# A change to a kernel

A Trainium2 kernel in raw Bass. Each change is traced through the code before it is run; then its result is given, and at the end why.

## The inputs

From the reference program:

~~~python
D_MODEL = 2048
BATCH = 1
SEQ = 512
DEPTH = 1
DEC_BATCH = 8
DEC_SEQ = 8
PAST_LEN = 1024
PAGE_SIZE = 128
MIX_WIDTH = D_MODEL
GLA_WIDTH = MIX_WIDTH // 2
SWA_WIDTH = MIX_WIDTH - GLA_WIDTH
GLA_HEADS = 4
GLA_DK = (GLA_WIDTH // 2) // GLA_HEADS
GLA_DV = GLA_WIDTH // GLA_HEADS
GLA_GATE_RANK = 16
GLA_TAU = 16.0
GLA_CHUNK = 64
SWA_HEAD_DIM = 64
SWA_HEADS = SWA_WIDTH // SWA_HEAD_DIM
SWA_KV_HEADS = 2
SWA_GROUP = SWA_HEADS // SWA_KV_HEADS
WINDOW = 128
SWA_BLOCK = WINDOW
ROPE_THETA = 10000.0
PEER_N_KEYS = 128
PEER_EXPERTS = PEER_N_KEYS * PEER_N_KEYS
PEER_HEADS = 8
PEER_QDIM = 128
PEER_HALF = PEER_QDIM // 2
PEER_TOPK = 16
PEER_TOKEN_BLOCK = 128
EPS = 1e-6
NEG_INF = -1e30
PROJ_SPLITS = (GLA_HEADS * GLA_DK,
               GLA_HEADS * GLA_DK,
               GLA_WIDTH,
               GLA_WIDTH,
               GLA_GATE_RANK,
               SWA_WIDTH,
               SWA_KV_HEADS * SWA_HEAD_DIM,
               SWA_KV_HEADS * SWA_HEAD_DIM)
def setup_inputs(seed: int = 0) -> dict:
    key = jax.random.key(seed)
    ks = jax.random.split(key, 20)
    f = jnp.float32
    n = lambda i, shape, scale: jax.random.normal(ks[i], shape, f) * scale
    win_c = min(WINDOW, PAST_LEN)
    return {
        'x_prompt': n(0, (BATCH, SEQ, D_MODEL), 1.0),
        'x_sample': n(1, (DEC_BATCH, DEC_SEQ, D_MODEL), 1.0),
        'state_gla': n(2, (DEPTH, DEC_BATCH, GLA_HEADS, GLA_DK, GLA_DV), 0.5),
        'cache_win_k': n(3, (DEPTH, DEC_BATCH, win_c, SWA_KV_HEADS, SWA_HEAD_DIM), 1.0),
        'cache_win_v': n(4, (DEPTH, DEC_BATCH, win_c, SWA_KV_HEADS, SWA_HEAD_DIM), 1.0),
        'g_attn': 1.0 + n(5, (DEPTH, D_MODEL), 0.02),
        'w_in': n(6, (DEPTH, D_MODEL, PROJ_WIDTH), D_MODEL ** -0.5),
        'w_gate_up': n(7, (DEPTH, GLA_GATE_RANK, GLA_HEADS * GLA_DK), GLA_GATE_RANK ** -0.5),
        'b_gate': n(8, (DEPTH, GLA_HEADS * GLA_DK), 0.1),
        'g_gla_out': 1.0 + n(9, (DEPTH, GLA_DV), 0.02),
        'attn_sinks': n(10, (DEPTH, SWA_HEADS), 0.5),
        'w_out': n(11, (DEPTH, MIX_WIDTH, D_MODEL), MIX_WIDTH ** -0.5),
        'g_ffn': 1.0 + n(12, (DEPTH, D_MODEL), 0.02),
        'w_peer_q': n(13, (DEPTH, D_MODEL, PEER_HEADS * PEER_QDIM), D_MODEL ** -0.5),
        'peer_sub_keys': n(14, (DEPTH, PEER_HEADS, 2, PEER_N_KEYS, PEER_HALF), PEER_HALF ** -0.5),
        'peer_u': n(15, (DEPTH, PEER_EXPERTS, D_MODEL), D_MODEL ** -0.5),
        'peer_v': n(16, (DEPTH, PEER_EXPERTS, D_MODEL), PEER_HEADS ** -0.5),
        'g_final': 1.0 + n(17, (D_MODEL,), 0.02),
    }
def setup_inputs(seed=0):
    import zlib
    import numpy as np
    out = dict(_drawn_inputs(seed))
    spreads = {}
    factors = {'g_gla_out': 3.362, 'attn_sinks': 7.112, 'g_final': 7.967, 'g_ffn': 3.727}
    for name, (base, spread) in spreads.items():
        noise = np.random.default_rng([zlib.crc32(name.encode()), seed]).standard_normal(out[name].shape)
        drawn = base * np.exp(spread * noise) if base else spread * noise
        out[name] = __import__('jax').numpy.asarray(drawn.astype(out[name].dtype))
    for name, factor in factors.items():
        out[name] = (out[name] * factor).astype(out[name].dtype)
    return out
~~~

## The kernel

This version passes the check below. Parts that the changes do not touch are left out, as marked.

~~~python
from contextlib import ExitStack
import concourse.bass as bass
from concourse import mybir
ALU = mybir.AluOpType
ACT = mybir.ActivationFunctionType
AX_X = mybir.AxisListType.X
F32 = mybir.dt.float32
F32R = mybir.dt.float32r
U32 = mybir.dt.uint32
P = 128
D = 2048
KC = D // P
SEQ = 512
DEC_BATCH, DEC_SEQ = 8, 8
SAMPLES = DEC_BATCH * DEC_SEQ
TOKENS = SEQ + SAMPLES
PROMPT_TILES = SEQ // P
TILES = 5
STRIDE = (TOKENS - P) // (TILES - 1)
W_IN_SLICES = 14
HALF = TOKENS // 2
HI, LO = 0, 1
PASSES = ((HI, HI), (HI, LO), (LO, HI))
# ... lines 24 to 26 left out
GLA_CHUNK = 64
SWA_HEADS, HD, KV = 16, 64, 2
PAIRS = SWA_HEADS // 2
WINDOW = 128
EPS = 1e-6
GA0 = 0
Q0 = GA0 + GATE_RANK
K0 = Q0 + GLA_HEADS * DK
V0 = K0 + GLA_HEADS * DK
R0 = V0 + GLA_HEADS * DV
SQ0 = R0 + GLA_HEADS * DV
SK0 = SQ0 + SWA_HEADS * HD
SV0 = SK0 + KV * HD
PROJ = SV0 + KV * HD
N_KEYS = 128
PHEADS = 8
TOPK = 16
SEL = PHEADS * TOPK
NEG = -3.0e38
class Chip:
    pass
def stage(nc):
    ctx = ExitStack()
    sems = []
    def clear():
        nc.clear_and_free_semaphores(sems)
        nc.all_engine_barrier()
    ctx.callback(clear)
    def sb(name, shape, dt=F32):
        return ctx.enter_context(nc.sbuf_tensor(name, shape, dt))
    def sem(name):
# ... lines 58 to 190 stand in the diff
        rounded, split = sem(name + "_rounded"), sem(name + "_split")
# ... lines 192 to 197 stand in the diff
                if more:
# ... lines 199 to 205 stand in the diff
                for t in range(TILES):
                    rows = P if t == TILES - 1 else STRIDE
                    pool.wait_ge(moved, n * TILES + (TILES + t + 1))
# ... lines 209 to 231 stand in the diff
                                  ALU.subtract).then_inc(split, 1)
            def move(n, s, more):
                if more:
                    lo(n + 1, 1 - s)
                for t in range(TILES):
# ... lines 237 to 253 stand in the diff
        raw, w = [slot[0] for slot in slots], [[slot[1 + part] for slot in slots] for part in (HI, LO)]
        h_t = sb("mq_h_t", [P, KC, TOKENS])
        normed = sb("mq_normed", [P, 2, 4, HALF])
        square = sb("mq_square", [P, 2, HALF])
        squares = sb("mq_squares", [P, TOKENS])
        scale = sb("mq_scale", [P, TOKENS])
        ones = sb("mq_ones", [P, P])
        raw_here = [sem(f"mq_raw_here{s}") for s in range(2)]
        x_here = [sem(f"mq_x_here{g}") for g in range(4)]
        rounded, split, summed, moved = (sem("mq_" + x) for x in ("rounded", "split", "summed", "moved"))
        squared, tallied, cleared, whole = (sem("mq_" + x) for x in ("squared", "tallied", "cleared", "whole"))
        meaned, rooted, inverted, scaled = (sem("mq_" + x) for x in ("meaned", "rooted", "inverted", "scaled"))
        hi_ready, lo_ready, h_stored = (sem("mq_" + x) for x in ("hi_ready", "lo_ready", "h_stored"))
        block = ctx.enter_context(nc.Block())
        merges = [(half, n) for half in range(2) for n in range(KC)]
        queries = [(half, h) for half in range(2) for h in range(PHEADS)]
        steps = len(merges) + len(queries)
        group_of = {KC * (half + 1) + 1 + g: (half, g) for half in range(2) for g in range(4)}
        def columns(half):
            return slice(half * HALF, (half + 1) * HALF)
        def group(g):
            return slice(4 * g, 4 * g + 4)
        @block.sync
        def _(sp):
            for t in range(steps):
                if t >= 2:
                    sp.wait_ge(split, t - 1)
                src = c.d.w_out[t % KC] if t < len(merges) else c.d.w_peer_q[(t - len(merges)) % PHEADS]
                sp.dma_start(raw[t % 2][:, :, :], src).then_inc(raw_here[t % 2], 16)
                if t < 4:
                    sp.dma_start(h_t[:, group(t), :], c.d.x_t[:, group(t), :]).then_inc(x_here[t], 16)
        @block.gpsimd
        def _(pool):
            pool.wait_ge(cleared, 2)
            for t, (half, n) in enumerate(merges):
# ... lines 289 to 291 left out
                pool.tensor_tensor(squares[:, columns(half)], squares[:, columns(half)], square[:, t % 2, :], ALU.add).then_inc(tallied, 1)
                if half == 1:
                    pool.dma_start(c.d.h_t[:, n, :], h_t[:, n, :]).then_inc(h_stored, 16)
            pool.wait_ge(h_stored, 16 * KC)
        @block.scalar
        def _(act):
            def hi(t):
                act.wait_ge(raw_here[t % 2], 16 * (t // 2 + 1))
                if t >= 2:
                    act.wait_ge(summed, t - 1)
                act.activation(w[HI][t % 2][:, :, :], raw[t % 2][:, :, :], ACT.Copy).then_inc(rounded, 1)
            hi(0)
            for t in range(steps):
                if t + 1 < steps:
                    hi(t + 1)
                if t < len(merges):
                    half, n = merges[t]
                    act.wait_ge(moved, t + 1)
                    if t >= 2:
                        act.wait_ge(tallied, t - 1)
                    act.activation(square[:, t % 2, :], h_t[:, n, columns(half)], ACT.Square).then_inc(squared, 1)
                if t in (KC, 2 * KC):
                    half = t // KC - 1
                    act.wait_ge(meaned, half + 1)
                    act.activation(scale[:, columns(half)], scale[:, columns(half)], ACT.Sqrt).then_inc(rooted, 1)
                if t in group_of:
                    half, g = group_of[t]
                    act.wait_ge(scaled, 4 * half + g + 1)
                    act.activation(c.act[HI][:, group(g), columns(half)], normed[:, g % 2], ACT.Copy).then_inc(hi_ready, 1)
        @block.vector
        def _(dve):
            def lo(t):
                dve.wait_ge(rounded, t + 1)
                dve.tensor_tensor(w[LO][t % 2][:, :, :], raw[t % 2][:, :, :], w[HI][t % 2][:, :, :].bitcast(F32), ALU.subtract).then_inc(split, 1)
            def act_lo(half, g):
                dve.wait_ge(hi_ready, 4 * half + g + 1)
                at = slice(None), group(g), columns(half)
                dve.tensor_tensor(c.act[LO][at], normed[:, g % 2], c.act[HI][at].bitcast(F32), ALU.subtract).then_inc(lo_ready, 1)
            dve.memset(squares[:, :], 0.0).then_inc(cleared, 1)
            dve.memset(ones[:, :], 1.0).then_inc(cleared, 1)
            lo(0)
            for t in range(steps):
                if t + 1 < steps:
                    lo(t + 1)
                dve.wait_ge(summed, t + 1)
                bank = c.bank[:, t % 4, 0:HALF]
                if t < len(merges):
                    half, n = merges[t]
                    dve.wait_ge(x_here[n // 4], 16)
                    dve.tensor_tensor(h_t[:, n, columns(half)], bank, h_t[:, n, columns(half)], ALU.add).then_inc(moved, 1)
                else:
                    half, h = queries[t - len(merges)]
                    dve.tensor_copy(c.query_t[:, h, columns(half)], bank).then_inc(moved, 1)
                if t in (KC, 2 * KC):
                    half = t // KC - 1
                    dve.wait_ge(whole, half + 1)
                    dve.tensor_scalar(scale[:, columns(half)], c.bank[:, 4 + half, 0:HALF], 1.0 / D, EPS, ALU.mult, ALU.add).then_inc(meaned, 1)
                    dve.wait_ge(rooted, half + 1)
                    dve.reciprocal(scale[:, columns(half)], scale[:, columns(half)]).then_inc(inverted, 1)
                    dve.wait_ge(inverted, half + 1)
                if t - 1 in group_of:
                    act_lo(*group_of[t - 1])
                if t in group_of:
# ... lines 355 to 362 left out
                    last.then_inc(scaled, 1)
        @block.tensor
        def _(pe):
            pe.wait_ge(cleared, 2)
            for t in range(steps):
                half = merges[t][0] if t < len(merges) else queries[t - len(merges)][0]
                pe.wait_ge(split, t + 1)
                if t >= 4:
                    pe.wait_ge(moved, t - 3)
                if t >= len(merges):
                    pe.wait_ge(lo_ready, 4 * (half + 1))
                product(pe, c.bank[:, t % 4, 0:HALF], lambda part, k: w[part][t % 2][:, k, :],
                        lambda part, k: c.act[part][:, k, columns(half)]).then_inc(summed, 1)
# ... lines 376 to 379 left out
def attend(nc, c, kind):
# ... lines 381 to 383 left out
    CL = GLA_CHUNK if prompt else DEC_SEQ
    NC = T // CL
    NB = SWA_HEADS if prompt else DEC_BATCH
# ... lines 387 to 389 left out
    def sb(name, shape, dt=F32):
        return sb_(kind + "_" + name, shape, dt)
    def sem(name, n=1):
        s = sem_(kind + "_" + name)
        per[id(s)] = n
        return s
    with ctx:
# ... lines 397 to 449 left out
        const_here = sem("const_here")
# ... lines 451 to 470 left out
        exped, sink_exped, totalled, inverted = sem("exped", NB), sem("sink_exped"), sem("totalled"), sem("inverted")
# ... lines 472 to 474 left out
        kept, stored = sem("kept", 3), sem("stored")
# ... lines 476 to 481 left out
        def wait(eng, s, i, n=None):
            eng.wait_ge(s, i * per[id(s)] + (per[id(s)] if n is None else n))
        def end_turn(eng, i):
            for s in (gla_heads_ready, swa_heads_ready, kept, state_ready):
                wait(eng, s, i)
                eng.sem_inc(c.held, 1)
# ... lines 488 to 494 left out
        def tokens(i):
            return bass.ds(i * P, P) if prompt else slice(SEQ, TOKENS)
        consts = [(tri, c.d.tri[kind]), (suf, c.d.suf[kind]), (ind, c.d.ind[kind]), (inside, c.d.inside[kind]),
# ... lines 498 to 508 left out
        P_BANK = 4 if prompt else 3
# ... lines 510 to 514 left out
        def move_probs(eng, i, n):
            wait(eng, p_turned, i, n + 1)
            src = c.bank[:, P_BANK + n % 4, :].rearrange("p (a b q) -> p a b q", a=2, b=2)
            if not prompt:
                nc.scalar.activation(probs_t[:, 2 * n:2 * n + 2, :], src[:, :, 0, :], ACT.Copy)
                nc.scalar.activation(probs_old_t[:, 2 * n:2 * n + 2, :], src[0:DEC_SEQ, :, 1, :], ACT.Copy).then_inc(p_ready[n % 2], 1)
            elif n % 2:
                nc.vector.tensor_copy(probs_t[:, 2 * n:2 * n + 2, :, :], src).then_inc(p_ready[1], 1)
            else:
                nc.scalar.activation(probs_t[:, 2 * n:2 * n + 2, :, :], src, ACT.Copy).then_inc(p_ready[0], 1)
# ... lines 525 to 541 left out
        def _(sp):
            def load(t, dst, src, here, first, end):
                at = bass.ds(t * P, P) if prompt else slice(SEQ, TOKENS)
                sp.sem_inc(c.held, 1)
                sp.dma_start(dst[0:T, first:end], src[at, first:end]).then_inc(here, 16)
# ... lines 547 to 567 left out
            else:
                sp.wait_ge(const_here, all_consts)
# ... lines 570 to 572 left out
                for dst, src in ((k_old, ck), (v_old, cv)):
                    sp.dma_start(dst[:], src[:, 0:DEC_SEQ, :].rearrange("b t f -> t b f")).then_inc(old_here, 16)
# ... lines 575 to 582 left out
            else:
# ... lines 584 to 586 left out
                for b in range(NB):
                    rows = slice(b * DEC_SEQ, (b + 1) * DEC_SEQ)
# ... lines 589 to 599 left out
        def _(pool):
# ... lines 601 to 639 left out
            def turn(i, more):
                if more:
                    wait(pool, q_turned, i)
                    wait(pool, k_turned, i)
                    pool.sem_inc(c.held, 1)
                    rope(i + 1)
                weigh_swa(i)
                weigh_gla(i)
                wait(pool, mixed, i)
                wait(pool, sv_here, i)
                pool.sem_inc(c.held, 1)
                pool.tensor_copy(v_before[:, :], cur[:, SV0:SV0 + KV * HD]).then_inc(kept, 1)
                pool.tensor_copy(k_t[:, :, 0:WINDOW], k_t[:, :, WINDOW:KW]).then_inc(kept, 1)
                pool.tensor_copy(mask[:, :], mask_all[:, :]).then_inc(kept, 1)
                end_turn(pool, i)
# ... lines 655 to 663 left out
        def _(act):
# ... lines 665 to 697 left out
            def queries(i):
                wait(act, q_turned, i)
                if prompt:
                    for n in range(2):
                        act.activation(q_t[:, 4 * n:4 * n + 4, :], c.bank[:, n, :].rearrange("p (k t) -> p k t", k=4), ACT.Copy,
                                       scale=HD ** -0.5).then_inc(q_t_ready, 1)
                else:
                    act.activation(q_t[:, :, :].rearrange("p k t -> p (k t)").rearrange("p (b k t) -> p k b t", b=NB, k=PAIRS),
                                   b0.rearrange("p (k b t) -> p k b t", b=NB, k=PAIRS), ACT.Copy,
                                   scale=HD ** -0.5).then_inc(q_t_ready, 1)
# ... lines 708 to 892 left out
        def _(pe):
# ... lines 894 to 902 left out
            def linear_attention(i):
# ... lines 904 to 920 left out
                if prompt:
                    for n, bank in ((0, 4), (1, 0)):
                        rows = slice(n * CL, (n + 1) * CL)
# ... lines 924 to 957 left out
            def scores_of_keys(i):
# ... lines 959 to 966 left out
                if prompt:
# ... lines 968 to 973 left out
                    for h in range(SWA_HEADS):
# ... lines 975 to 977 left out
                        rows = slice(par * HD, (par + 1) * HD)
# ... lines 979 to 982 left out
                else:
# ... lines 984 to 997 left out
                    for b in range(NB):
                        n = b // 2
                        wait(pe, k_t_ready, i, b + 1)
                        for g in range(KV):
                            for par in range(2):
                                rows = slice(par * HD, (par + 1) * HD)
# ... lines 1004 to 1009 left out
            def turn_probs(i):
                for n in range(NB // 2):
# ... lines 1012 to 1016 left out
                    for a in range(2):
                        for half in range(2):
                            dst = c.bank[:, P_BANK + n % 4, (2 * a + half) * P:(2 * a + half + 1) * P]
# ... lines 1020 to 1073 left out
FETCH = 8
# ... lines 1075 to 1077 left out
STEP = 8
# ... lines 1079 to 1084 left out
def route(nc, c, raw, u):
    ctx, sb, sem = stage(nc)
    HP = 2 * PHEADS
    with ctx:
# ... lines 1089 to 1097 left out
        first = sb("rt_first", [P, 2, STEP, N_KEYS])
# ... lines 1099 to 1114 left out
        raw = raw + [sb("rt_raw", [P, KC, P])]
        const_here, query_ready, scored, score_ready = sem("rt_const"), sem("rt_query_ready"), sem("rt_scored"), sem("rt_score_ready")
        found, shifted, exped = sem("rt_found"), sem("rt_shifted"), sem("rt_exped")
        compared, summed, gated, tallied = (
            sem("rt_" + x) for x in ("compared", "summed", "gated", "tallied"))
        turned, moved, tabled, token_ready = (sem("rt_" + x) for x in ("turned", "moved", "tabled", "token_ready"))
        keyed = sem("rt_keyed")
        raw_here, hot_stored = [[sem(f"rt_{x}{s}") for s in range(n)] for x, n in (("raw_here", 3), ("hot_stored", 2))]
# ... lines 1123 to 1130 left out
        def rows(begin, end, row):
# ... lines 1132 to 1145 left out
        def _(sp):
            def load(g, m, row):
                sp.sem_inc(c.held, 1)
                sp.dma_start(raw[m % 3][:, :, :], c.d.u_t[bass.ds(row, 1)].rearrange("a p k e -> (a p) k e")).then_inc(raw_here[m % 3], 16)
# ... lines 1150 to 1253 left out
        def _(dve):
# ... lines 1255 to 1353 left out
            def turn(i):
                if i < TILES - 1:
                    pick_keys(i + 1)
                gather(i)
                if i < TILES - 1:
                    pick_sums(i + 1)
                if i < SPARSE_TILES:
                    addresses(i)
                else:
                    keep(i - SPARSE_TILES)
# ... lines 1364 to 1388 left out
        def _(pe):
            def scores(i):
                pe.wait_ge(query_ready, i + 1)
                pe.wait_ge(score_ready, i + 1)
                for h in range(PHEADS):
                    for half in range(2):
                        rows = slice(64 * half, 64 * half + 64)
# ... lines 1396 to 1450 left out
def experts(nc, c, raw_u, u, total):
    ctx, sb, sem = stage(nc)
    with ctx:
# ... lines 1454 to 1458 left out
        at = sb("at", [P, 2, 2 * FETCH], U32)
# ... lines 1460 to 1476 left out
        def _(sp):
# ... lines 1478 to 1484 left out
            def load_gates(n):
                sp.sem_inc(c.held, 1)
                sp.dma_start(gates[:, :, :, :].rearrange("j g i t -> j g (i t)"),
                             c.d.gates[:, :, bass.ds(n, 2), :].rearrange("g j i t -> j g (i t)")).then_inc(g_here, 16)
# ... lines 1489 to 1505 left out
            def turn(b, last):
                for q in range(ROWS):
                    if q % 2 and not (last >= 1 and q == 3) and last < 2:
                        sp.wait_ge(weighed, b * ROWS + (q + 5))
                        load_gates(b * ROWS + (q + 5))
                    if not (last == 2 and q >= 1):
                        sp.wait_ge(v_split, b * ROWS + (q + 2))
                        load_v(b + (q + 3) // ROWS, (q + 3) % ROWS, (q + 3) % 2)
                    if not last:
                        sp.wait_ge(u_split, b * ROWS + (q + 7))
                        load_u(b * ROWS + (q + 8), q % 2)
# ... lines 1517 to 1525 left out
        def _(pool):
            def fetch_row(b, s, k):
                pool.wait_ge(taken, b * FETCH + (k + 1))
                pool.sem_inc(c.held, 1)
                pool.indirect_dma_start(fetched[:, k % 2, :], None, c.d.v,
                                        bass.IndirectOffsetOnAxis(ap=at[:, s, k:k + 1], axis=0)).then_inc(fetched_here[k % 2], 16)
            def fetch_hot(s, k):
                pool.indirect_dma_start(hot_s[:, k:k + 1], None, row_elements,
                                        bass.IndirectOffsetOnAxis(ap=at[:, s, FETCH + k:FETCH + k + 1], axis=0)).then_inc(hot_s_here, 16)
            def turn(b, s, more):
                pool.wait_ge(coef_s_ready, b + 1)
                pool.sem_inc(c.held, 1)
                width = 2 * FETCH if more else FETCH
                pool.tensor_copy(at[:, s, 0:width].unsqueeze(1), c.table[:, bass.ds(b + 1, 1), 0:width]).then_inc(at_ready, 1)
                pool.wait_ge(at_ready, b + 2)
                pool.sem_inc(c.held, 1)
                for k in range(FETCH):
                    fetch_row(b, s, k)
                    if more:
                        if k == 0:
                            pool.wait_ge(coef_s_ready, b + 2)
                            pool.sem_inc(c.held, 1)
                        fetch_hot(s, k)
# ... lines 1549 to 1556 left out
            pool.dma_start(c.d.proj[0:P, 0:D], total[:, :]).then_inc(total_stored, 16)
# ... lines 1558 to 1564 left out
        def _(act):
            def u_hi(n, s, uses):
                act.wait_ge(u_here[s], uses)
                act.wait_ge(dotted, n + 1)
                act.activation(u[HI][s][:, :, :], raw_u[s][:, :, :], ACT.Copy).then_inc(u_rounded, 1)
            def v_hi(n, s, uses):
                act.wait_ge(v_here[s], uses)
                act.wait_ge(mixed, n * CHUNKS)
                act.activation(v_slot(HI, s), raw_v[:, s].rearrange("e r (a d) -> e (r a) d", d=SPARSE), ACT.Copy).then_inc(v_rounded, 1)
# ... lines 1574 to 1576 left out
            def coef_hi(b):
                act.wait_ge(weighed, b * ROWS + ROWS)
                act.wait_ge(mixed, b * (ROWS * CHUNKS) + CHUNKS)
                act.activation(coef[HI][:, :, :], hot[:, :, :], ACT.Copy).then_inc(coef_rounded, 1)
# ... lines 1581 to 1585 left out
            act.activation(v_slot(HI, 0), raw_v[:, 0].rearrange("e r (a d) -> e (r a) d", d=SPARSE), ACT.Copy).then_inc(v_rounded, 1)
            coef_hi(0)
            def turn(b, last):
                for q in range(ROWS):
                    if last < 2:
                        if q == 0:
                            act.wait_ge(coef_split, b + 1)
                        gelu(b * ROWS + (q + 4), q)
                    if not (last == 2 and q == 3):
                        v_hi(b * ROWS + (q + 1), (q + 1) % 2, b * 32 + (16 * ((q + 1) // 2) + 16))
                    if not (last == 2 or (last == 1 and q >= 2)):
                        u_hi(b * ROWS + (q + 6), q % 2, b * 32 + 16 * ((q + 6) // 2))
                if last < 2:
                    coef_hi(b + 1)
# ... lines 1600 to 1604 left out
        def _(dve):
            def u_lo(n, s):
                dve.wait_ge(u_rounded, n + 1)
                dve.tensor_tensor(u[LO][s][:, :, :], raw_u[s][:, :, :], u[HI][s][:, :, :].bitcast(F32), ALU.subtract).then_inc(u_split, 1)
            def v_lo(n, s):
                dve.wait_ge(v_rounded, n + 1)
                dve.tensor_tensor(v_slot(LO, s), raw_v[:, s].rearrange("e r (a d) -> e (r a) d", d=SPARSE),
                                  v_slot(HI, s).bitcast(F32), ALU.subtract).then_inc(v_split, 1)
# ... lines 1613 to 1617 left out
            def coef_lo(b):
                dve.wait_ge(coef_rounded, b + 1)
                dve.tensor_tensor(coef[LO][:, :, :], hot[:, :, :], coef[HI][:, :, :].bitcast(F32), ALU.subtract).then_inc(coef_split, 1)
            def coefs_of_slots(b):
# ... lines 1622 to 1624 left out
                dve.tensor_tensor(coef_s[:, :].unsqueeze(1), hot_s[:, :].unsqueeze(1), c.gate_s[:, bass.ds(b, 1), :], ALU.mult).then_inc(coef_s_ready, 1)
# ... lines 1626 to 1652 left out
            def turn(b, last):
                coefs_of_slots(b)
                for q in range(ROWS):
                    if last < 2:
                        weigh(b * ROWS + (q + 4), q, b * 32 + (16 * (q // 2) + 48))
                    take(b, 2 * q)
                    add(b, q, 0)
                    add(b, q, 1)
                    if not (last == 2 and q == 3):
                        v_lo(b * ROWS + (q + 1), (q + 1) % 2)
                    add(b, q, 2)
                    if not (last == 2 or (last == 1 and q >= 2)):
                        u_lo(b * ROWS + (q + 6), q % 2)
                    add(b, q, 3)
                    if q == 3 and last < 2:
                        coef_lo(b + 1)
                    take(b, 2 * q + 1)
# ... lines 1670 to 1679 left out
        def _(pe):
            def dots(n, s, reused=True):
# ... lines 1682 to 1684 left out
                product(pe, c.bank[:, s, 0:DENSE], lambda part, k: u[part][s][:, k, :],
                        lambda part, k: c.act[part][:, k, SPARSE:TOKENS]).then_inc(dotted, 1)
# ... lines 1687 to 1695 left out
            def turn(b, last):
                pe.wait_ge(coef_split, b + 1)
                for q in range(ROWS):
                    outputs(b, q)
                    if not (last == 2 or (last == 1 and q >= 3)):
                        dots(b * ROWS + (q + 5), (q + 1) % 2)
# ... lines 1702 to 1707 left out
def finish(nc, c, h, total):
    ctx, sb, sem = stage(nc)
    with ctx:
# ... lines 1711 to 1713 left out
        gain = sb("fi_gain", [P, D])
        stat = sb("fi_stat", [P, TILES, 4])
        gain_here, total_here, added, turned, completed = (
            sem("fi_" + s) for s in ("gain_here", "total_here", "added", "turned", "completed"))
        stored = [sem(f"fi_stored{s}") for s in range(2)]
        summed, meaned, rooted, inverted, scaled = (sem("fi_" + s) for s in ("summed", "meaned", "rooted", "inverted", "scaled"))
        h_here = [sem(f"fi_h_here{i}") for i in range(TILES)]
        block = ctx.enter_context(nc.Block())
# ... lines 1722 to 1729 left out
        def _(sp):
            for i in range(2, TILES):
                sp.dma_start(h[i], c.d.h_t[:, :, FINISH_TILES[i]:FINISH_TILES[i] + P]).then_inc(h_here[i], 16)
            for i, at in enumerate(FINISH_TILES):
                sp.wait_ge(scaled, i + 1)
                skip = P - SAMPLES if at == TOKENS - P else 0
                sp.dma_start(c.d.y[at + skip:at + P, :], out[skip:P, i % 2, :]).then_inc(stored[i % 2], 16)
            for s in range(2):
                sp.wait_ge(stored[s], 16 * ((TILES + 1 - s) // 2))
        @block.scalar
        def _(act):
            act.dma_start(gain[:, :], c.d.g_final).then_inc(gain_here, 16)
            act.dma_start(first_total[:, :], c.d.proj[0:P, 0:D]).then_inc(total_here, 16)
            for i, at in enumerate(FINISH_TILES):
                if at in totals:
                    act.wait_ge(completed, i - dense_before(i) + 1)
                else:
                    act.wait_ge(turned, i + 1)
                act.activation(h[i].rearrange("p (b k) t -> p b (k t)", b=4), sums(i), ACT.Square,
                               accum_out=stat[:, i, 0:1]).then_inc(summed, 1)
                act.wait_ge(meaned, i + 1)
                act.activation(stat[:, i, 2:3], stat[:, i, 1:2], ACT.Sqrt).then_inc(rooted, 1)
        @block.vector
        def _(dve):
            def add(i):
                at = FINISH_TILES[i]
                if at in totals:
                    if at == 0:
                        dve.wait_ge(total_here, 16)
                    dve.wait_ge(turned, i + 1)
# ... lines 1760 to 1765 left out
            for i in range(TILES):
                if i + 1 < TILES:
# ... lines 1768 to 1770 left out
                dve.wait_ge(summed, i + 1)
                dve.tensor_scalar(stat[:, i, 1:2], stat[:, i, 0:1], 1.0 / D, EPS, ALU.mult, ALU.add).then_inc(meaned, 1)
                dve.wait_ge(rooted, i + 1)
                dve.reciprocal(stat[:, i, 3:4], stat[:, i, 2:3]).then_inc(inverted, 1)
                dve.wait_ge(inverted, i + 1)
                if i >= 2:
                    dve.wait_ge(stored[i % 2], 16 * (i // 2))
                dve.scalar_tensor_tensor(out=out[:, i % 2, :].rearrange("p (b n) -> p b n", b=4), in0=sums(i), scalar=stat[:, i, 3:4],
                                         in1=gain[:, :].rearrange("p (b n) -> p b n", b=4),
                                         op0=ALU.mult, op1=ALU.mult).then_inc(scaled, 1)
        @block.tensor
        def _(pe):
            for i, at in enumerate(FINISH_TILES):
                if at not in totals:
                    pe.wait_ge(added, dense_before(i) + 1)
                elif i >= 2:
                    pe.wait_ge(h_here[i], 16)
                if i >= 2:
                    pe.wait_ge(scaled, i - 1)
                for n in range(KC):
                    last = pe.transpose(c.bank[:, 4 * (i % 2) + n // 4, n % 4 * P:(n % 4 + 1) * P], h[i][:, n, :], c.ident[:, :])
                last.then_inc(turned, 1)
def build(nc, d):
    c = Chip()
    c.d = d
    with ExitStack() as ctx:
        c.bank = ctx.enter_context(nc.psum_tensor("bank", [P, 8, 512], F32))
        c.act = [ctx.enter_context(nc.sbuf_tensor(name, [P, KC, TOKENS], F32R)) for name in ("act_hi", "act_lo")]
        c.ident = ctx.enter_context(nc.sbuf_tensor("ident", [P, P], F32))
        c.g_attn = ctx.enter_context(nc.sbuf_tensor("g_attn", [P, KC], F32))
        c.g_ffn = ctx.enter_context(nc.sbuf_tensor("g_ffn", [P, KC], F32))
        c.held = ctx.enter_context(nc.semaphore("held"))
        c.table = ctx.enter_context(nc.sbuf_tensor("table", [P, SPARSE_TILES * BATCHES + 1, 2 * FETCH], U32))
        c.gate_s = ctx.enter_context(nc.sbuf_tensor("gate_s", [P, SPARSE_TILES * BATCHES, FETCH], F32))
# ... lines 1805 to 1812 stand in the diff
                  for part, dt in (("raw", F32), ("hi", F32R), ("lo", F32R))] for name in ("first", "other")]
        raw, u = [slot[0] for slot in slots], [[slot[1 + part] for slot in slots] for part in (HI, LO)]
        with ExitStack() as routing:
            c.query_t = routing.enter_context(nc.sbuf_tensor("query_t", [P, PHEADS, TOKENS], F32))
            merge_and_query(nc, c, slots)
            c.picks_t = routing.enter_context(nc.sbuf_tensor("picks_t", [P, 3, DENSE], F32))
            route(nc, c, raw, u)
        c.y_t = ctx.enter_context(nc.sbuf_tensor("y_t", [P, KC, DENSE], F32))
        total = ctx.enter_context(nc.sbuf_tensor("total", [P, D], F32))
        experts(nc, c, raw, u, total)
        finish(nc, c, raw, total)
def _chunk_arrays(T, CL):
    import numpy as np
    s, t = np.arange(T)[:, None], np.arange(T)[None, :]
    same = s // CL == t // CL
    one = lambda m: np.ascontiguousarray(m.astype(np.float32))
    inside = one(same & (s <= t))
    own = one(s // CL == np.arange(T // CL)[None, :])
    return inside / np.float32(TAU), one(same & (s > t)) / np.float32(TAU), own / np.float32(TAU), inside, own
def _trig():
    import math
    import numpy as np
    half = HD // 2
    inv = np.exp(np.float32(-math.log(10000.0)) * np.arange(half, dtype=np.float32) * np.float32(2.0 / HD)).astype(np.float32)
    pos = np.concatenate([np.arange(SEQ), 1024 + np.arange(SAMPLES) % DEC_SEQ]).astype(np.float32)
    ang = (pos[:, None] * inv[None, :]).astype(np.float32)
    return np.concatenate([np.cos(ang), np.sin(ang)], axis=1)
def _masks():
    import numpy as np
    masked = np.float32(-1e30)
    q, s = np.arange(P)[:, None], np.arange(2 * WINDOW)[None, :]
    later = np.where((s > q) & (s <= q + WINDOW), np.float32(0), masked)
    first = np.where(s >= WINDOW, later, masked)
    t, j = np.arange(P)[:, None] % DEC_SEQ, np.arange(DEC_SEQ + WINDOW)[None, :]
    sample = np.where((j > t) & (j <= t + WINDOW), np.float32(0), masked)
    return first.astype(np.float32), later.astype(np.float32), sample.astype(np.float32)
def kernel(**inputs):
# ... lines 1850 to 1855 left out
    x = np.concatenate([a["x_prompt"].reshape(SEQ, D), a["x_sample"].reshape(SAMPLES, D)])
    w = a["w_in"][0]
    ga = 2 * GLA_HEADS * DK + 2 * GLA_HEADS * DV
    w = np.concatenate([w[:, ga:ga + GATE_RANK], w[:, :ga], w[:, ga + GATE_RANK:]], axis=1)
    def slices(m, n):
        return put(m.reshape(KC, P, m.shape[1] // n, n).transpose(2, 1, 0, 3))
    def rows(v):
        return put(np.broadcast_to(v.reshape(1, -1), (P, v.size)))
    tri_p, suf_p, ind_p, inside_p, _ = _chunk_arrays(P, GLA_CHUNK)
    tri_s, suf_s, ind_s, inside_s, own = _chunk_arrays(SAMPLES, DEC_SEQ)
    first, later, sample = _masks()
    sinks = a["attn_sinks"][0]
    by_row = sinks.reshape(KV, PAIRS // KV, 2).transpose(0, 2, 1).reshape(-1)
    arrays = {
        "x": x, "x_t": x.T.reshape(KC, P, TOKENS).transpose(1, 0, 2),
        "w_in": slices(w, PROJ // W_IN_SLICES),
        "w_out": slices(a["w_out"][0], P),
        "w_peer_q": slices(a["w_peer_q"][0], P),
        "g_attn": put(a["g_attn"][0].reshape(KC, P).T), "g_ffn": put(a["g_ffn"][0].reshape(KC, P).T),
        "g_out": rows(a["g_gla_out"][0]), "g_final": rows(a["g_final"]),
        "gate_w": np.concatenate([a["w_gate_up"][0], a["b_gate"]], axis=0),
        "sinks_prompt": rows(sinks), "sinks_sample": put(np.repeat(by_row, DEC_SEQ).reshape(P, 1)),
# ... lines 1878 to 1881 left out
        "u_t": put(a["peer_u"][0].reshape(N_KEYS, P, KC, P).transpose(0, 3, 2, 1)),
# ... lines 1883 to 1886 left out
        "mask_prompt": first, "mask_later": later, "mask_sample": sample,
        "rank16": rows(np.arange(TOPK, dtype=np.float32)), "number": rows(np.arange(N_KEYS, dtype=np.float32)),
    }
    arrays = {k: put(v) for k, v in arrays.items()}
    outs = {
        "y": (TOKENS, D),
# ... lines 1893 to 1896 left out
    scratch = {"proj": (TOKENS, PROJ), "h_t": (P, KC, TOKENS), "gates": (GROUPS, N_KEYS, N_KEYS, GROUP), "hot": (AHEAD, P, TOKENS)}
    nc = bacc.Bacc("TRN2", target_bir_lowering=False, num_devices=1)
    d = types.SimpleNamespace()
    for k, v in arrays.items():
        vars(d)[k] = nc.dram_tensor("in_" + k, v.shape, mybir.dt.from_np(v.dtype), kind="ExternalInput").ap()
    for k, shape in outs.items():
        vars(d)[k] = nc.dram_tensor("out_" + k, shape, F32, kind="ExternalOutput").ap()
    for k, shape in scratch.items():
# ... lines 1905 to 1920 left out
~~~

## The check

Each version is built for the chip and then run in the instruction-level simulator with its race detector on. The run must end, and the outputs must be finite and agree with the reference within bounds. A version can fail by a data race, a semaphore race, a deadlock, NaN or inf, wrong values, a read of memory that it has not written, or a refusal by the build. The simulator fills memory that was never written with NaN and refuses most reads of bytes that still belong to an earlier tile.

## Change 1, to the kernel above

~~~diff
--- before.py
+++ after.py
@@ -58,133 +58,153 @@
         sems.append(nc.alloc_semaphore(name))
         return sems[-1]
     return ctx, sb, sem
-def each_tile(eng, turn):
-    with eng.Fori(0, TILES // 2) as i:
-        for s in range(2):
-            turn(i * 2 + s, s, True)
-    turn(TILES - 1, 0, False)
-def in_pairs(eng, count, step):
-    with eng.Fori(0, count // 2 - 1) as i:
-        for s in range(2):
-            step(i * 2 + s, s, True)
-    for s in range(2):
-        step(count - 2 + s, s, s == 0)
 def product(pe, out, stationary, moving):
     for k in range(KC):
         for n, (a, b) in enumerate(PASSES):
             last = pe.matmul(out, stationary(a, k), moving(b, k), start=(k == 0 and n == 0),
                              stop=(k == KC - 1 and n == len(PASSES) - 1))
     return last
-def norm_transpose(nc, c, name, src, gain, weights, first):
+def norm_and_first_slice(nc, c, src, gain, weights, first, next_raw, dst):
     ctx, sb, sem = stage(nc)
     with ctx:
-        rows = sb(name + "_rows", [P, 2, D])
-        square = sb(name + "_square", [P, D])
-        scaled = sb(name + "_scaled", [P, D])
-        gained = sb(name + "_gained", [P, KC, P])
-        stat = sb(name + "_stat", [P, 2, 4])
-        loaded = [sem(f"{name}_loaded{s}") for s in range(2)]
-        summed, meaned, rooted, inverted = (sem(name + "_" + s) for s in ("summed", "meaned", "rooted", "inverted"))
+        cols = weights.shape[3]
+        rows = sb("norm1_rows", [P, 2, D])
+        square = sb("norm1_square", [P, D])
+        scaled = sb("norm1_scaled", [P, D])
+        gained = sb("norm1_gained", [P, KC, P])
+        stat = sb("norm1_stat", [P, 2, 4])
+        out = sb("norm1_out", [P, 2, cols])
+        loaded = [sem(f"norm1_loaded{s}") for s in range(2)]
+        summed, meaned, rooted, inverted = (sem("norm1_" + s) for s in ("summed", "meaned", "rooted", "inverted"))
         scaled_ready, turned, moved, rounded, split = (
-            sem(name + "_" + s) for s in ("scaled_ready", "turned", "moved", "rounded", "split"))
-        first_here, first_rounded, first_split = (sem(name + "_first_" + s) for s in ("here", "rounded", "split"))
-        const_here = sem(name + "_const_here")
+            sem("norm1_" + s) for s in ("scaled_ready", "turned", "moved", "rounded", "split"))
+        first_here, first_rounded, first_split, next_here = (
+            sem("norm1_" + s) for s in ("first_here", "first_rounded", "first_split", "next_here"))
+        const_here, projected, out_ready = (sem("norm1_" + s) for s in ("const_here", "projected", "out_ready"))
+        stored = [sem(f"norm1_stored{s}") for s in range(2)]
         consts = [(c.ident, c.d.ident), (c.g_attn, c.d.g_attn), (c.g_ffn, c.d.g_ffn)]
         block = ctx.enter_context(nc.Block())
         raw, hi, lo = first
+        def part(k):
+            return slice(None), slice(4 * k, 4 * k + 4), slice(None)
+        def tokens(i):
+            return slice(i * STRIDE, i * STRIDE + P)
+        def width(i):
+            return P if i == TILES - 1 else STRIDE
         @block.gpsimd
         def _(pool):
             pool.wait_ge(loaded[0], 16)
-            pool.sem_inc(c.held, 1)
             pool.dma_start(raw[:, :, :], weights[0]).then_inc(first_here, 16)
-            with pool.Fori(0, TILES - 1) as i:
-                pool.wait_ge(first_rounded, i + 1)
-                pool.sem_inc(c.held, 1)
-                at = slice(None), bass.ds(i * 4, 4), slice(None)
-                pool.tensor_tensor(lo[at], raw[at], hi[at].bitcast(F32), ALU.subtract).then_inc(first_split, 1)
+            for k in range(4):
+                pool.wait_ge(first_rounded, k + 1)
+                pool.tensor_tensor(lo[part(k)], raw[part(k)], hi[part(k)].bitcast(F32), ALU.subtract).then_inc(first_split, 1)
+            for i in range(TILES):
+                pool.wait_ge(out_ready, i + 1)
+                pool.dma_start(dst[i * STRIDE:i * STRIDE + width(i), 0:cols], out[0:width(i), i % 2, :]).then_inc(stored[i % 2], 16)
+            for s in range(2):
+                pool.wait_ge(stored[s], 16 * ((TILES + 1 - s) // 2))
         @block.sync
         def _(sp):
-            def load(i, s, more):
-                sp.wait_ge(scaled_ready, i + 1)
-                sp.sem_inc(c.held, 1)
-                sp.dma_start(rows[:, s, :], src[bass.ds(i * STRIDE, P), :]).then_inc(loaded[s], 16)
-            each_tile(sp, load)
+            for i in range(TILES):
+                if i >= 2:
+                    sp.wait_ge(scaled_ready, i - 1)
+                sp.dma_start(rows[:, i % 2, :], src[tokens(i), :]).then_inc(loaded[i % 2], 16)
+            sp.dma_start(next_raw[:, :, :], weights[1]).then_inc(next_here, 16)
+            sp.wait_ge(next_here, 16)
         @block.scalar
         def _(act):
-            def root(i, s):
-                act.wait_ge(loaded[s], i * 8 + 8 * (2 - s))
+            def root(i):
+                s = i % 2
+                act.wait_ge(loaded[s], 16 * (i // 2 + 1))
                 act.activation(square[:, :], rows[:, s, :], ACT.Square, accum_out=stat[:, s, 0:1]).then_inc(summed, 1)
                 act.wait_ge(meaned, i + 1)
                 act.activation(stat[:, s, 2:3], stat[:, s, 1:2], ACT.Sqrt).then_inc(rooted, 1)
-            def turn(i, s, more):
-                if more:
-                    root(i + 1, 1 - s)
+            for to, from_dram in consts:
+                act.dma_start(to[:], from_dram).then_inc(const_here, 16)
+            root(0)
+            for i in range(TILES):
+                if i + 1 < TILES:
+                    root(i + 1)
                 for k in range(4):
-                    act.wait_ge(moved, i * 4 + (k + 5))
-                    act.wait_ge(split, i * 4 + (k + 1))
-                    act.sem_inc(c.held, 1)
-                    act.activation(c.act[HI][:, 4 * k:4 * k + 4, bass.ds(i * STRIDE, P)], gained[:, 4 * k:4 * k + 4, :],
-                                   ACT.Copy).then_inc(rounded, 1)
-                if more:
-                    at = slice(None), bass.ds(i * 4, 4), slice(None)
+                    act.wait_ge(moved, i * 4 + (k + 1))
+                    act.activation(c.act[HI][:, 4 * k:4 * k + 4, tokens(i)], gained[:, 4 * k:4 * k + 4, :], ACT.Copy).then_inc(rounded, 1)
+                if i < 2:
                     act.wait_ge(first_here, 16)
-                    act.sem_inc(c.held, 1)
-                    act.activation(hi[at], raw[at], ACT.Copy).then_inc(first_rounded, 1)
-            for dst, from_dram in consts:
-                act.dma_start(dst[:], from_dram).then_inc(const_here, 16)
-            root(0, 0)
-            each_tile(act, turn)
+                    for k in range(2 * i, 2 * i + 2):
+                        act.activation(hi[part(k)], raw[part(k)], ACT.Copy).then_inc(first_rounded, 1)
         @block.vector
         def _(dve):
-            def mean(i, s):
+            def mean(i):
+                s = i % 2
                 dve.wait_ge(summed, i + 1)
                 dve.tensor_scalar(stat[:, s, 1:2], stat[:, s, 0:1], 1.0 / D, EPS, ALU.mult, ALU.add).then_inc(meaned, 1)
-            def scale(i, s):
+            def scale(i):
+                s = i % 2
                 dve.wait_ge(rooted, i + 1)
                 dve.reciprocal(stat[:, s, 3:4], stat[:, s, 2:3]).then_inc(inverted, 1)
                 dve.wait_ge(inverted, i + 1)
+                if i:
+                    dve.wait_ge(turned, i * 4)
                 dve.tensor_scalar(scaled[:, :], rows[:, s, :], stat[:, s, 3:4], None, ALU.mult).then_inc(scaled_ready, 1)
-            def turn(i, s, more):
-                if more:
-                    mean(i + 1, 1 - s)
+            def move(i):
+                dve.wait_ge(projected, i + 1)
+                if i >= 2:
+                    dve.wait_ge(stored[i % 2], 16 * (i // 2))
+                dve.tensor_copy(out[0:width(i), i % 2, :], c.bank[0:width(i), 4 + i % 4, 0:cols]).then_inc(out_ready, 1)
+            mean(0)
+            scale(0)
+            dve.wait_ge(const_here, 16 * len(consts))
+            for i in range(TILES):
+                if i + 1 < TILES:
+                    mean(i + 1)
                 for k in range(4):
                     dve.wait_ge(turned, i * 4 + (k + 1))
-                    dve.wait_ge(split, i * 4 + (k + 1))
+                    if i:
+                        dve.wait_ge(split, (i - 1) * 4 + (k + 1))
                     dve.tensor_tensor(gained[:, 4 * k:4 * k + 4, :], c.bank[:, k, :].rearrange("p (k t) -> p k t", k=4),
                                       gain[:, 4 * k:4 * k + 4].unsqueeze(2).broadcast_to([P, 4, P]),
                                       ALU.mult).then_inc(moved, 1)
-                if more:
-                    scale(i + 1, 1 - s)
+                if i + 1 < TILES:
+                    scale(i + 1)
                 for k in range(4):
                     dve.wait_ge(rounded, i * 4 + (k + 1))
-                    at = (slice(None), slice(4 * k, 4 * k + 4), bass.ds(i * STRIDE, P))
+                    at = (slice(None), slice(4 * k, 4 * k + 4), tokens(i))
                     dve.tensor_tensor(c.act[LO][at], gained[:, 4 * k:4 * k + 4, :], c.act[HI][at].bitcast(F32),
                                       ALU.subtract).then_inc(split, 1)
-            dve.sem_inc(scaled_ready, 2)
-            dve.sem_inc(moved, 4)
-            dve.sem_inc(split, 4)
-            mean(0, 0)
-            scale(0, 0)
-            dve.wait_ge(const_here, 16 * len(consts))
-            dve.sem_inc(c.held, 1)
-            each_tile(dve, turn)
+                if i >= 3:
+                    move(i - 3)
+            for i in range(2, TILES):
+                move(i)
         @block.tensor
         def _(pe):
-            def turn(i, s, more):
-                pe.wait_ge(scaled_ready, i + 3)
+            def turn(i):
+                pe.wait_ge(scaled_ready, i + 1)
                 for k in range(4):
-                    pe.wait_ge(moved, i * 4 + (k + 1))
+                    if i:
+                        pe.wait_ge(moved, (i - 1) * 4 + (k + 1))
                     for j in range(4):
                         n = 4 * k + j
                         last = pe.transpose(c.bank[:, k, j * P:(j + 1) * P], scaled[:, n * P:(n + 1) * P], c.ident[:, :])
                     last.then_inc(turned, 1)
+            def products(i):
+                pe.wait_ge(first_split, 4)
+                pe.wait_ge(split, 4 * i + 4)
+                if i >= 4:
+                    pe.wait_ge(out_ready, i - 3)
+                product(pe, c.bank[0:width(i), 4 + i % 4, 0:cols], lambda which, k: c.act[which][:, k, i * STRIDE:i * STRIDE + width(i)],
+                        lambda which, k: (hi, lo)[which][:, k, :]).then_inc(projected, 1)
             pe.wait_ge(const_here, 16 * len(consts))
-            each_tile(pe, turn)
-def project(nc, c, name, weights, first, dst):
+            for i in range(TILES):
+                turn(i)
+                if i >= 2:
+                    products(i - 2)
+            for i in range(TILES - 2, TILES):
+                products(i)
+def project(nc, c, name, weights, first, next_raw, dst):
     ctx, sb, sem = stage(nc)
     with ctx:
         slices, cols = weights.shape[0], weights.shape[3]
-        raw = [first[0], sb(name + "_raw", [P, KC, cols])]
+        raw = [first[0], next_raw]
         w = [[first[1 + part], sb(name + tag, [P, KC, cols], F32R)] for part, tag in ((HI, "_hi"), (LO, "_lo"))]
         out = sb(name + "_out", [P, TILES, cols])
         raw_here = [sem(f"{name}_raw_here{s}") for s in range(2)]
@@ -192,6 +212,11 @@
         stored, out_free = [[sem(f"{name}_{x}{t}") for t in range(TILES)] for x in ("stored", "out_free")]
         summed, moved = sem(name + "_summed"), sem(name + "_moved")
         block = ctx.enter_context(nc.Block())
+        def each_slice(eng, step):
+            with eng.Fori(0, slices // 2 - 1) as i:
+                for s in (1, 0):
+                    step(i * 2 + (2 - s), s, True)
+            step(slices - 1, 1, False)
         @block.sync
         def _(sp):
             def load(n, s, more):
@@ -199,7 +224,7 @@
                     sp.wait_ge(split, n + 1)
                     sp.sem_inc(c.held, 1)
                     sp.dma_start(raw[1 - s][:, :, :], weights[bass.ds(n + 1, 1)].rearrange("a p k n -> (a p) k n")).then_inc(raw_here[1 - s], 16)
-            in_pairs(sp, slices, load)
+            each_slice(sp, load)
         @block.gpsimd
         def _(pool):
             def store(n, s, more):
@@ -209,23 +234,24 @@
                     pool.sem_inc(c.held, 1)
                     pool.dma_start(dst[t * STRIDE:t * STRIDE + rows, bass.ds(n * cols, cols)], out[0:rows, t, :]).then_inc(stored[t], 16)
                 for t in range(TILES):
-                    pool.wait_ge(stored[t], n * 16 + 16)
+                    pool.wait_ge(stored[t], n * 16)
                     pool.sem_inc(out_free[t], 1)
-            in_pairs(pool, slices, store)
+            each_slice(pool, store)
         @block.scalar
         def _(act):
             def hi(n, s, more):
                 if more:
-                    act.wait_ge(raw_here[1 - s], n * 8 + (16 - 8 * s))
+                    act.wait_ge(raw_here[1 - s], n * 8 + 8 * s)
                     act.wait_ge(summed, n * TILES + 2 * TILES)
                     act.activation(w[HI][1 - s][:, :, :], raw[1 - s][:, :, :], ACT.Copy).then_inc(rounded, 1)
-            in_pairs(act, slices, hi)
+            act.activation(w[HI][1][:, :, :], raw[1][:, :, :], ACT.Copy).then_inc(rounded, 1)
+            each_slice(act, hi)
         @block.vector
         def _(dve):
             dve.sem_inc(split, 2)
-            dve.sem_inc(moved, TILES)
+            dve.sem_inc(moved, 2 * TILES)
             for t in range(TILES):
-                dve.sem_inc(out_free[t], 1)
+                dve.sem_inc(out_free[t], 2)
             def lo(n, s):
                 dve.wait_ge(rounded, n)
                 dve.tensor_tensor(w[LO][s][:, :, :], raw[s][:, :, :], w[HI][s][:, :, :].bitcast(F32),
@@ -237,17 +263,18 @@
                     dve.wait_ge(out_free[t], n + 1)
                     dve.wait_ge(summed, n * TILES + (2 * TILES + t + 1))
                     dve.tensor_copy(out[:, t, :], c.bank[:, t, 0:cols]).then_inc(moved, 1)
-            in_pairs(dve, slices, move)
+            lo(1, 1)
+            each_slice(dve, move)
         @block.tensor
         def _(pe):
-            pe.sem_inc(summed, 2 * TILES)
+            pe.sem_inc(summed, 3 * TILES)
             def products(n, s, more):
                 pe.wait_ge(split, n + 2)
                 for t in range(TILES):
                     pe.wait_ge(moved, n * TILES + (t + 1))
                     product(pe, c.bank[:, t, 0:cols], lambda part, k: c.act[part][:, k, t * STRIDE:t * STRIDE + P],
                             lambda part, k: w[part][s][:, k, :]).then_inc(summed, 1)
-            in_pairs(pe, slices, products)
+            each_slice(pe, products)
 def merge_and_query(nc, c, slots):
     ctx, sb, sem = stage(nc)
     with ctx:
@@ -1805,8 +1832,9 @@
         with ExitStack() as projection:
             first = [projection.enter_context(nc.sbuf_tensor("slice_" + name, [P, KC, PROJ // W_IN_SLICES], dt))
                      for name, dt in (("raw", F32), ("hi", F32R), ("lo", F32R))]
-            norm_transpose(nc, c, "norm1", d.x, c.g_attn, d.w_in, first)
-            project(nc, c, "proj", d.w_in, first, d.proj)
+            next_raw = projection.enter_context(nc.sbuf_tensor("next_raw", [P, KC, PROJ // W_IN_SLICES], F32))
+            norm_and_first_slice(nc, c, d.x, c.g_attn, d.w_in, first, next_raw, d.proj)
+            project(nc, c, "proj", d.w_in, first, next_raw, d.proj)
         attend(nc, c, "prompt")
         attend(nc, c, "sample")
         slots = [[ctx.enter_context(nc.sbuf_tensor(name + "_" + part, [P, KC, P], dt))
~~~

### Trace

1. The hunks in order.
 - Helpers: `each_tile` and `in_pairs` are removed.
 - `norm_transpose` becomes `norm_and_first_slice`. It is unrolled, writes `next_raw`, forms slice 0 of the projection in banks 4 to 7, and stages it in `out` [P, 2, cols]. New semaphores are `next_here`, `projected`, `out_ready` and `stored`. The initial increments of `scaled_ready`, `moved` and `split` go.
 - `project`: `raw[1]` becomes `next_raw`, `each_slice` covers slices from 1, and the thresholds of `stored` and `raw_here` and the initial counts of `moved`, `out_free` and `summed` change.
 - `build`: `next_raw` is allocated beside `first`.

2. Shapes. PROJ = 16+512+512+1024+1024+1024+128+128 = 4368, so cols = 4368/14 = 312, or 1248 bytes, inside one 2 KiB bank. STRIDE = 448/4 = 112. `width` gives 112, 112, 112, 112, 128, and 4*112+128 = 576, so the stores cover every row of `proj` once.

3. Space. `next_raw` is 16*312*4 = 19968 bytes.
 - The projection stage formerly held its own second raw of that size, so its total is unchanged.
 - The norm stage holds `c.act` 73728, constants 640, `first` 59904, `next_raw` 19968, and locals 16384+3*8192+32+2496 = 43488: 197728 in all.
 - `project`'s own remaining tensors are 39936+6240 = 46176, more than those 43488. The norm stage is therefore smaller than a stage that already fits, whatever `table` and `gate_s` take.

4. Row loads. Is `rows` overwritten early? Load 2 waits `scaled_ready` 1, load 4 waits 3. Scaling of tile i-2 follows `rooted`, which follows the Square that reads the same rows. Both readers are done. `loaded[0]` reaches 16, 32, 48 for tiles 0, 2, 4 and the waits are `16 * (i // 2 + 1)`. Tile 2 is issued only after tile 0's full count was consumed, so no partial counts mix. The pool wait for 16 needs tile 0's full count too.

5. `stat` and `scaled`. Act writes stat[s,0] for tile i after having waited `meaned` i-1. The Sqrt of tile i waits `meaned` i+1, and that mean comes after the waited reciprocal of tile i-2. `scale(i)` waits `turned, i * 4`, so tile i-1's transposes have finished before `scaled` changes. The reciprocal of tile i precedes that wait, but `scale(i-1)` had already waited on transposes that needed tile i-2's scaled write.

6. The removed act wait on `split`. Tile i writes columns 112i to 112i+127, and the first 16 were tile i-1's. Can act overwrite `c.act[HI]` while DVE subtracts tile i-1? Act waits `moved` i*4+k+1. DVE issues that move only after `dve.wait_ge(split, (i - 1) * 4 + (k + 1))`, so the subtraction is complete. The same wait protects `gained`. Closed transitively.

7. Products against later tiles. Products(1) reads columns 112 to 223; tile 2 writes from 224. Products(0) reads 0 to 111. The reading width is STRIDE, so the 16-column overlap is never read early. `pe.wait_ge(split, 4 * i + 4)` covers all four LO groups of tile i, and these follow the HI groups through `rounded`. Tile 4 reads 448 to 575 at `split` 20.

8. First slice. Pool loads `raw` through `first_here`. Act at i=0 rounds parts 0 and 1, at i=1 parts 2 and 3. Pool waits 1, 2, 3, 4 and writes `lo`. PE waits `first_split` 4 before products(0). `hi` and `lo` keep F32R outputs, and every operand is SBUF on the pool side. `(hi, lo)[which]` agrees with HI=0, LO=1.

9. PSUM. Transposes use banks 0 to 3 and turn(i) waits `moved` (i-1)*4+k+1. Products use banks 4, 5, 6, 7, 4. Products(4) waits `out_ready` 1, which is move(0) finishing its read of bank 4. Is stale PSUM read for M=112? The copy takes `0:width(i)`, exactly what was written. The start matmul clears the bits of every quadrant it touches, as the Trainium skill's PSUM page says, and nothing else accumulates in that bank. The operands are 112 columns stationary and 312 moving, both within limits.

10. Can the order lock? PE order: turn0, turn1, turn2, prod0, turn3, prod1, turn4, prod2, prod3, prod4. DVE makes scale(3) in iteration 2 and scale(4) in iteration 3 before move(0). Prod0 needs split 4, from iteration 0. Move(0) needs prod0, already behind turn2. Move(1) in iteration 4 needs prod1, issued before turn4. Prod3 needs split 16, from iteration 3; prod4 needs split 20, from iteration 4, and out_ready 1. Every chain runs forward.

11. `out` reuse. Move(2) waits stored[0] 16, move(3) waits stored[1] 16, move(4) waits stored[0] 32. The pool DMA for tile i follows `out_ready` i+1, so stores sharing a semaphore are not in flight together. Final waits are 48 and 32, matching three and two stores.

12. `next_raw`. SP loads `weights[1]` and waits `next_here` 16 before its program ends, so the full DMA has landed. `project`'s first act instruction reads it after the block ends and `clear()` runs `nc.all_engine_barrier()`. The writer precedes the reader.

13. `each_slice`. `Fori(0, 6)` gives n = 1,2 ; 3,4 ; … ; 11,12, with s = 1,0. The last call is (13, 1). Parity is right and slice 0 comes from step 11. Does `raw_here` fit? n=1: raw_here[0] 16; n=2: raw_here[1] 16; n=3: 32; n=12: 96, the sixth load (3,5,…,13). Right.

14. `split` and `rounded`. Split starts at 2 and lo(1) makes 3. Products(1) waits 3; load(1) waits 2 to fill raw[0], free since the norm stage; load(2) waits 3, so raw[1] has been subtracted. The direct activation makes rounded 1 for lo(1), and hi(1) makes 2 for lo(2). General lo(n+1) waits n+1, correct.

15. `summed`. It starts at 15 and products(n) ends at 15+5n. hi(n) waits 5n+10, which is products(n-1) done, so both HI and (through `rounded`) LO slots are free. Move(1,t) waits 16+t, exactly its product. At n=13: 76+t against 75+t+1, equal.

16. `moved`. It starts at 10. PE at n waits 5n+t+1, which equals 10+5(n-2)+t+1, move(n-1,t). Pool waits 5n+5+t+1: at n=1 11+t, its own move. `out_free` starts at 2; move(1) waits 2; the pool adds one after stored[t] 16, giving 3 for n=2. At n=13 stored reaches 13*16 = 208, which is the final wait. All agree.

17. Removed helpers. Printed code in these two stages no longer calls `each_tile` or `in_pairs`. Some driver lines of the other stages are left out, so not all their callers can be checked, and nothing printed shows a remaining use.

18. Weighing. The riskiest new access is PE reading `c.act` while later tiles still write it. It closes by `split, 4 * i + 4` and the 112-column reading width. The shifted counts in `project` match at first, middle and last slices. No fault was found in printed lines, and the forecast is a pass, with the omitted callers as the main residue.

Verdict before the run: it passes the check (chance of passing: 88 in 100).

### Result

The version passed the check.

## Why change 1 passed

A near version failed with a semaphore race:

~~~text
SemaphoreRace: DVE (I-295) waits for semaphore $119 norm1_stored >= 16, which can be met by Pool (I-63) (incremented it to 16) and also by Pool (I-65) (incremented it to 32): on hardware the wait may pass after either.
~~~

From that version to this one:

~~~diff
--- before.py
+++ after.py
@@ -81,5 +81,6 @@
         first_here, first_rounded, first_split, next_here = (
             sem("norm1_" + s) for s in ("first_here", "first_rounded", "first_split", "next_here"))
-        const_here, projected, out_ready, stored = (sem("norm1_" + s) for s in ("const_here", "projected", "out_ready", "stored"))
+        const_here, projected, out_ready = (sem("norm1_" + s) for s in ("const_here", "projected", "out_ready"))
+        stored = [sem(f"norm1_stored{s}") for s in range(2)]
         consts = [(c.ident, c.d.ident), (c.g_attn, c.d.g_attn), (c.g_ffn, c.d.g_ffn)]
         block = ctx.enter_context(nc.Block())
@@ -100,6 +101,7 @@
             for i in range(TILES):
                 pool.wait_ge(out_ready, i + 1)
-                pool.dma_start(dst[i * STRIDE:i * STRIDE + width(i), 0:cols], out[0:width(i), i % 2, :]).then_inc(stored, 16)
-            pool.wait_ge(stored, 16 * TILES)
+                pool.dma_start(dst[i * STRIDE:i * STRIDE + width(i), 0:cols], out[0:width(i), i % 2, :]).then_inc(stored[i % 2], 16)
+            for s in range(2):
+                pool.wait_ge(stored[s], 16 * ((TILES + 1 - s) // 2))
         @block.sync
         def _(sp):
@@ -148,5 +150,5 @@
                 dve.wait_ge(projected, i + 1)
                 if i >= 2:
-                    dve.wait_ge(stored, 16 * (i - 1))
+                    dve.wait_ge(stored[i % 2], 16 * (i // 2))
                 dve.tensor_copy(out[0:width(i), i % 2, :], c.bank[0:width(i), 4 + i % 4, 0:cols]).then_inc(out_ready, 1)
             mean(0)
~~~

The place that could most easily have broken is the two-slot `out` ring. Move 2 overwrites slot 0 while the store of tile 1 may still be in flight.

In the near version every store raised one `stored`, and DVE waited `stored, 16 * (i - 1)`. The message's wait for 16 matches move 2. Its Pool I-63 and I-65 are likely the stores of tiles 0 and 1. Store 1 waits only for `out_ready` 2, not for store 0 to land.

The Trainium skill's DMA page says each engine posts its own +1, so a later DMA's increments can fill an earlier one's count. The remedy here is therefore one semaphore per in-flight slot, and the message reports the same ambiguity. Slot 0 could be overwritten while still being read on a chip (not run).

The passing version raises `stored[i % 2]`, and DVE waits `stored[i % 2], 16 * (i // 2)`. Store 2 waits `out_ready` 3. That follows move 2, which waited stored[0] at 16, so two stores never share a semaphore in flight. Stores 3 and 4 wait likewise, behind stored[1] at 16 and stored[0] at 32. The final waits are 48 and 32.

The trace in hindsight. The forecast was right. Step 11 decided it: "stores sharing a semaphore are not in flight together", through `out_ready` i+1 and the DVE wait before each reuse. Step 4 applied the same test to `loaded`. Recounting the 197728 bytes, the raw_here value 96, the summed value 76+t, and the moved, out_free and 208 counts changes nothing. Step 18 ranked the `c.act` reads as the riskiest access, while the near run points at the stores; both were closed. Step 17 rested on left-out lines; the result settles that no removed helper was still needed, and that the space sufficed.

To carry over. When a kernel adds a ring of DMA stores over several slots, check, for each wait of a compute engine for slot reuse, whether a store that the wait does not count can raise the same semaphore while ordered neither after the wait nor after the increments that it counts, and if so expect one semaphore per slot.
